# A change to a kernel

A Trainium2 kernel in Tile for eight cores. Each change is traced through the code before it is run; then its result is given, and at the end why.

## The reference

~~~python
import jax, jax.numpy as jnp
from jax import lax
import numpy as np
D_MODEL = 2048
BATCH = 1
SEQ = 512
DEPTH = 1
CHUNK = 64
FOX_HEADS = 8
FOX_HEAD_DIM = 128
FOX_WIDTH = FOX_HEADS * FOX_HEAD_DIM
Q_BLOCK = 128
FORGET_BIAS_INIT = 3.0
POOL_WINDOWS = (2, 4, 8, 16)
POOL_GROUPS = len(POOL_WINDOWS)
POOL_WIDTH = 1024
POOL_GROUP_DIM = POOL_WIDTH // POOL_GROUPS
N_BRANCHES = 2
IN_SPLITS = (
    FOX_WIDTH,
    2 * FOX_WIDTH,
    3 * FOX_WIDTH,
    3 * FOX_WIDTH + FOX_HEADS,
    3 * FOX_WIDTH + FOX_HEADS + POOL_WIDTH,
)
IN_COLS = 3 * FOX_WIDTH + FOX_HEADS + POOL_WIDTH + N_BRANCHES * D_MODEL
PEER_HEADS = 8
PEER_KEYS = 128
PEER_EXPERTS = PEER_KEYS * PEER_KEYS
PEER_QUERY_DIM = 256
PEER_HALF = PEER_QUERY_DIM // 2
PEER_TOPK = 16
PEER_TOKEN_BLOCK = 128
RMS_EPS = 1e-6
kernel_name = "hybrid_fox_pool_peer_block"
def rms_norm(x, g):
    xf = x.astype(jnp.float32)
    y = xf * lax.rsqrt(jnp.mean(xf * xf, axis=-1, keepdims=True) + RMS_EPS)
    return (y * g.astype(jnp.float32)).astype(x.dtype)
def forgetting_attention(q, k, v, log_f):
    seq = q.shape[2]
    c = jnp.cumsum(log_f, axis=-1)
    scale = FOX_HEAD_DIM ** -0.5
    outs = []
    for blk in range(seq // Q_BLOCK):
        q0 = blk * Q_BLOCK
        q1 = q0 + Q_BLOCK
        qb = q[:, :, q0:q1]
        kb = k[:, :, :q1]
        vb = v[:, :, :q1]
        logits = jnp.einsum('bhqd,bhkd->bhqk', qb, kb,
                            preferred_element_type=jnp.float32) * scale
        logits = logits + (c[:, :, q0:q1, None] - c[:, :, None, :q1])
        causal = jnp.arange(q0, q1)[:, None] >= jnp.arange(q1)[None, :]
        logits = jnp.where(causal, logits, -jnp.inf)
        p = jax.nn.softmax(logits, axis=-1)
        outs.append(jnp.einsum('bhqk,bhkd->bhqd', p.astype(v.dtype), vb))
    return jnp.concatenate(outs, axis=2)
def multiscale_pool(p, w_groups, scale):
    b, s, _ = p.shape
    pg = p.reshape(b, s, POOL_GROUPS, POOL_GROUP_DIM).astype(jnp.float32)
    csum = jnp.cumsum(pg, axis=1)
    pos = jnp.arange(s)
    outs = []
    for gi, w in enumerate(POOL_WINDOWS):
        cs = csum[:, :, gi]
        lagged = jnp.pad(cs, ((0, 0), (w, 0), (0, 0)))[:, :s]
        count = jnp.minimum(pos + 1, w).astype(jnp.float32)[None, :, None]
        outs.append((cs - lagged) / count - pg[:, :, gi])
    mixed = jnp.stack(outs, axis=2).astype(p.dtype)
    mixed = jnp.einsum('bsgc,gcd->bsgd', mixed, w_groups)
    return mixed.reshape(b, s, POOL_WIDTH) * scale
def peer(xn, w_query, sub_keys_1, sub_keys_2, expert_u, expert_v):
    b, s, d = xn.shape
    t = b * s
    xt = xn.reshape(t, d)
    q = (xt @ w_query).reshape(t, PEER_HEADS, PEER_QUERY_DIM).astype(jnp.float32)
    q1, q2 = q[..., :PEER_HALF], q[..., PEER_HALF:]
    s1 = jnp.einsum('thd,hkd->thk', q1, sub_keys_1.astype(jnp.float32))
    s2 = jnp.einsum('thd,hkd->thk', q2, sub_keys_2.astype(jnp.float32))
    v1, i1 = lax.top_k(s1, PEER_TOPK)
    v2, i2 = lax.top_k(s2, PEER_TOPK)
    cand = (v1[..., :, None] + v2[..., None, :]).reshape(t, PEER_HEADS, PEER_TOPK * PEER_TOPK)
    cand_idx = (i1[..., :, None] * PEER_KEYS + i2[..., None, :]).reshape(
        t, PEER_HEADS, PEER_TOPK * PEER_TOPK)
    top_s, top_pos = lax.top_k(cand, PEER_TOPK)
    expert_idx = jnp.take_along_axis(cand_idx, top_pos, axis=-1)
    gates = jax.nn.softmax(top_s, axis=-1).astype(xn.dtype)
    def token_block(args):
        xb, idx, g = args
        u = jnp.take(expert_u, idx, axis=0)
        a = jnp.einsum('thkd,td->thk', u, xb)
        hid = jax.nn.gelu(a) * g
        vsel = jnp.take(expert_v, idx, axis=0)
        return jnp.einsum('thk,thkd->td', hid, vsel)
    nb = t // PEER_TOKEN_BLOCK
    out = lax.map(token_block, (
        xt.reshape(nb, PEER_TOKEN_BLOCK, d),
        expert_idx.reshape(nb, PEER_TOKEN_BLOCK, PEER_HEADS, PEER_TOPK),
        gates.reshape(nb, PEER_TOKEN_BLOCK, PEER_HEADS, PEER_TOPK),
    ))
    return out.reshape(b, s, d)
def setup_float32(seed: int = 0) -> dict:
    key = jax.random.key(0)
    ks = jax.random.split(key, 20)
    f32 = jnp.float32
    def nrm(k, shape, std):
        return jax.random.normal(k, shape, f32) * std
    return {
        "x": nrm(ks[0], (BATCH, SEQ, D_MODEL), 1.0),
        "norm1_g": 1.0 + nrm(ks[1], (DEPTH, D_MODEL), 0.02),
        "w_in": nrm(ks[2], (DEPTH, D_MODEL, IN_COLS), D_MODEL ** -0.5),
        "forget_bias": FORGET_BIAS_INIT + nrm(ks[3], (DEPTH, FOX_HEADS), 0.5),
        "q_norm_g": 1.0 + nrm(ks[4], (DEPTH, FOX_HEAD_DIM), 0.02),
        "k_norm_g": 1.0 + nrm(ks[5], (DEPTH, FOX_HEAD_DIM), 0.02),
        "pool_group_w": nrm(ks[6], (DEPTH, POOL_GROUPS, POOL_GROUP_DIM, POOL_GROUP_DIM),
                            POOL_GROUP_DIM ** -0.5),
        "pool_scale": 1.0 + nrm(ks[7], (DEPTH, POOL_WIDTH), 0.02),
        "w_branch_attn": nrm(ks[8], (DEPTH, FOX_WIDTH, D_MODEL), FOX_WIDTH ** -0.5),
        "w_branch_pool": nrm(ks[9], (DEPTH, POOL_WIDTH, D_MODEL), POOL_WIDTH ** -0.5),
        "w_out": nrm(ks[10], (DEPTH, D_MODEL, D_MODEL), D_MODEL ** -0.5),
        "norm2_g": 1.0 + nrm(ks[11], (DEPTH, D_MODEL), 0.02),
        "peer_w_query": nrm(ks[12], (DEPTH, D_MODEL, PEER_HEADS * PEER_QUERY_DIM), D_MODEL ** -0.5),
        "peer_sub_keys_1": nrm(ks[13], (DEPTH, PEER_HEADS, PEER_KEYS, PEER_HALF), PEER_HALF ** -0.5),
        "peer_sub_keys_2": nrm(ks[14], (DEPTH, PEER_HEADS, PEER_KEYS, PEER_HALF), PEER_HALF ** -0.5),
        "peer_expert_u": nrm(ks[15], (DEPTH, PEER_EXPERTS, D_MODEL), D_MODEL ** -0.5),
        "peer_expert_v": nrm(ks[16], (DEPTH, PEER_EXPERTS, D_MODEL), PEER_HEADS ** -0.5),
    }
def reference_float32(x, norm1_g, w_in, forget_bias, q_norm_g, k_norm_g, pool_group_w, pool_scale,
              w_branch_attn, w_branch_pool, w_out, norm2_g, peer_w_query, peer_sub_keys_1,
              peer_sub_keys_2, peer_expert_u, peer_expert_v):
    b, s, _ = x.shape
    for l in range(DEPTH):
        h = rms_norm(x, norm1_g[l])
        proj = h @ w_in[l]
        q, k, v, fl, pin, gl = jnp.split(proj, IN_SPLITS, axis=-1)
        q = rms_norm(q.reshape(b, s, FOX_HEADS, FOX_HEAD_DIM), q_norm_g[l]).transpose(0, 2, 1, 3)
        k = rms_norm(k.reshape(b, s, FOX_HEADS, FOX_HEAD_DIM), k_norm_g[l]).transpose(0, 2, 1, 3)
        v = v.reshape(b, s, FOX_HEADS, FOX_HEAD_DIM).transpose(0, 2, 1, 3)
        log_f = jax.nn.log_sigmoid(fl.astype(jnp.float32)
                                   + forget_bias[l].astype(jnp.float32)).transpose(0, 2, 1)
        attn = forgetting_attention(q, k, v, log_f)
        y_attn = attn.transpose(0, 2, 1, 3).reshape(b, s, FOX_WIDTH) @ w_branch_attn[l]
        y_pool = multiscale_pool(pin, pool_group_w[l], pool_scale[l]) @ w_branch_pool[l]
        gates = jax.nn.sigmoid(gl.astype(jnp.float32)).astype(x.dtype).reshape(
            b, s, N_BRANCHES, D_MODEL)
        merged = gates[:, :, 0] * y_attn + gates[:, :, 1] * y_pool
        x = x + merged @ w_out[l]
        x = x + peer(rms_norm(x, norm2_g[l]), peer_w_query[l], peer_sub_keys_1[l],
                     peer_sub_keys_2[l], peer_expert_u[l], peer_expert_v[l])
    return x
_drawn_inputs = setup_float32
def setup_float32(seed=0):
    import zlib
    import numpy as np
    out = dict(_drawn_inputs(seed))
    spreads = {}
    factors = {'norm1_g': 2.707,
     'q_norm_g': 6.212,
     'k_norm_g': 5.889,
     'pool_scale': 9.072,
     'norm2_g': 8.0}
    for name, (base, spread) in spreads.items():
        noise = np.random.default_rng([zlib.crc32(name.encode()), seed]).standard_normal(out[name].shape)
        drawn = base * np.exp(spread * noise) if base else spread * noise
        out[name] = __import__('jax').numpy.asarray(drawn.astype(out[name].dtype))
    for name, factor in factors.items():
        out[name] = (out[name] * factor).astype(out[name].dtype)
    return out
def setup_inputs():
    return {k: jnp.asarray(v).astype(jnp.bfloat16) for k, v in setup_float32(0).items()}
def reference(**inputs):
    out = reference_float32(**{k: v.astype(jnp.float32) for k, v in inputs.items()})
    return jax.tree.map(lambda v: v.astype(jnp.bfloat16), out)
~~~

## The kernel

This version passes the check below. Parts that the changes do not touch are left out, as marked.

~~~python
import ml_dtypes
import numpy as np
import concourse.bass as bass
from concourse import mybir
BF = mybir.dt.bfloat16
F32 = mybir.dt.float32
I32 = mybir.dt.int32
U32 = mybir.dt.uint32
ACT = mybir.ActivationFunctionType
OP = mybir.AluOpType
AX = mybir.AxisListType.X
R8 = [list(range(8))]
C8 = ("core_a", "core_b", "hbm")
EPS = 1e-6
NT = 4
NSLOT = 25
RESERVE = 6
GPACE = 4
LPACE = 3
LAT = 0.2
WINDOWS = (2, 4, 8, 16)
PRIO = {
    "h": (3.269, 0.845, 3.291, 6.398),
    "forget": 1.472,
    "attn": (1.642, 2.567, 5.846, 3.079),
    "y": (2.457, 1.775, 4.556, 3.075),
    "o": (2.37, 2.616, 2.695, 6.408),
    "query": (2.109, 0.855, 2.663, 3.572),
    "norm": (5.097, 1.486, 3.074, 5.1),
    "x": 1.077,
    "out": 0.863,
    "e": (-0.141, 1.003, 3.069, 1.496),
    "p2": (5.1, 3.375, 5.12, 4.722),
    "mv": 6.225,
    "gather": 6.474,
    "prep": (0.863, 2.304, 2.643),
    "u": (2.36, 2.557, 6.772, 6.242, 4.123, 1.482, 2.912, 0.95),
    "p": (2.187, 2.686, 3.385, 3.821),
    "gates": (6.587, 8.684, 2.457, 9.675),
    "a": (8.657, 8.461, 8.101, 8.267),
}
VPRIO = {
    "chain": (-0.151, 0.873, 0.873, 1.632),
    "x": 8.943,
    "out": 2.515,
    "u": 8.481,
    "e": (1.462, 1.472, 1.482, 1.492),
    "p2": (1.297, 3.811, 1.123, 2.525),
    "prep": (5.413, 5.413, 5.413),
    "query": (4.113, 1.107, 8.613, 4.324),
    "norm": (2.879, 3.054, 5.865, 6.235),
    "p": (-0.151, -0.151, 7.802, -0.151),
    "gates": (2.119, 8.091, 7.811, 0.96),
}
ORDER = """
x0 cb x1 x2 wgt0 x3 wgt1 wbp wm0 wm1 wm2 wm4 wm6 wm5 cb2 cf
wgr wm3 wfl sk1 wo xo u0 sk0 wq u1 u2 u3 wba u4 u5 u6 u7
""".split()
def input_shard_spec():
    return {
        "w_branch_attn": (None, None, C8),
        "w_branch_pool": (None, None, C8),
        "w_out": (None, None, C8),
        "peer_w_query": (None, None, C8),
        "peer_sub_keys_1": (None, C8, None, None),
        "peer_sub_keys_2": (None, C8, None, None),
        "peer_expert_u": (None, C8, None),
        "forget_bias": (None, C8),
    }
def _consts():
    cb = np.zeros((128, 128 * 3 + 12 * 128 + 16 * 48 + 512), np.float32)
    q = np.arange(128)
    cb[:, 0:128] = np.eye(128)
    cb[:, 128:256] = np.where(q[None, :] <= q[:, None], 0.0, -1e30)
    cb[:, 256:384] = q[None, :]
    m = np.zeros((128, 3, 4, 128), np.float32)
    for g, w in enumerate(WINDOWS):
        for t in range(128):
            for tp in range(max(0, t - w + 1), t + 1):
                m[tp, 0, g, t] = 1.0 / min(t + 1, w)
                m[tp, 1, g, t] = 1.0 / w
            for tp in range(t - w + 1, 0):
                m[tp + 128, 2, g, t] = 1.0 / w
            m[t, 0, g, t] -= 1.0
            m[t, 1, g, t] -= 1.0
    cb[:, 384:1920] = m.reshape(128, -1)
    sel = np.zeros((16, 48), np.float32)
    sel[np.arange(16), np.arange(16) + 16] = 1.0
    cb[:, 1920:2688] = sel.reshape(1, -1)
    for r in range(12):
        cb[r, 2688 + 128 * (r // 3) : 2816 + 128 * (r // 3)] = 1.0
    cf = np.zeros((128, 168), np.float32)
    cf[:, 0:128] = (q[None, :] >= q[:, None]).astype(np.float32)
    cf[:, 128:144] = np.arange(16)[None, :]
    cf[:16, 144:160] = np.eye(16)
    cf[:, 160] = q
    bf = ml_dtypes.bfloat16
    return cb.astype(bf), cf
class Sched:
    def __init__(self):
        self.free = {}
        self.ev = {}
        self.res = {}
        self.thr = []
        self.lastx = 0.0
        self.n = 0
    def add(self, prio, gen, vprio=None):
        self.n += 1
        t = {"p": prio, "v": prio if vprio is None else vprio, "n": self.n, "g": gen, "r": 0.0, "q": None}
        self.thr.append(t)
        self._next(t, None)
    def _next(self, t, val):
        while True:
            try:
                t["q"] = t["g"].send(val)
            except StopIteration:
                self.thr.remove(t)
                return
            val = None
            k = t["q"][0]
            if k == "set":
                self.ev[t["q"][1]] = t["r"]
            elif k == "rel":
                self.res[t["q"][1]].append((t["r"], t["q"][2] if len(t["q"]) > 2 else 0))
            elif k == "prio":
                t["p"] = t["q"][1]
            else:
                return
    def run(self):
        while self.thr:
            moved = False
            for t in sorted(self.thr, key=lambda t: t["p"]):
                k = t["q"][0]
                if k == "w" and t["q"][1] in self.ev:
                    t["r"] = max(t["r"], self.ev[t["q"][1]])
                    self._next(t, None)
                    moved = True
                    break
                if k == "acq" and len(self.res[t["q"][1]]) > (t["q"][2]() if len(t["q"]) > 2 else 0):
                    pool = self.res[t["q"][1]]
                    tok = min(pool)
                    pool.remove(tok)
                    t["r"] = max(t["r"], tok[0])
                    self._next(t, tok[1])
                    moved = True
                    break
            if moved:
                continue
            best = None
            cand = []
            for t in self.thr:
                k, c = t["q"][0], t["q"][1]
                if k in ("w", "acq"):
                    continue
# ... lines 155 to 192 left out
def kernel(tc, ins, outs):
# ... lines 194 to 198 left out
    V = ins["peer_expert_v"][0]
    E = mybir.EngineType
    from contextlib import ExitStack
    es = ExitStack()
    with es:
        W = es.enter_context(tc.sbuf_pool(name="W", bufs=1))
        T = es.enter_context(tc.sbuf_pool(name="T", bufs=2))
        PS = es.enter_context(tc.psum_pool(name="PS", bufs=1))
        BIG = es.enter_context(tc.sbuf_pool(name="BIG", bufs=1))
        VB = es.enter_context(tc.sbuf_pool(name="VB", bufs=1))
        es.enter_context(tc.manual_schedule(engines={E.PE, E.DVE, E.Activation, E.Pool, E.SP}))
        sch = Sched()
        NB = {"g": 3, "t": 2, "a": 2, "po": 1}
        for k, n in NB.items():
            sch.res[k] = [(0.0, 0)] * n
        def ps(tag, shape, dt=F32, name=None):
            return PS.tile(shape, dt, tag=tag, name=name or tag, bufs=NB[tag])
        cb = W.tile([128, 3200], BF, name="cb")
        cf = W.tile([128, 168], F32, name="cf")
        d_cb = nc.inline_tensor(cb_np, name="cst_bf")
        d_cf = nc.inline_tensor(cf_np, name="cst_f")
        gr = W.tile([48, 128], BF, name="gr")
        wm = BIG.tile([128, 16, 512], BF, name="wm", offset=0)
        wgt = BIG.tile([128, 16, 2, 256], BF, name="wgt", offset=16384)
        hT = [BIG.tile([128, 16, 128], BF, name=f"hT{j}", offset=32768 + 4096 * j) for j in range(NT)]
        xts = [BIG.tile([128, 2048], BF, name=f"xt{j}", offset=49152 + 4096 * j) for j in range(NT)]
        wfl = W.tile([128, 16, 1], BF, name="wfl")
        fb = W.tile([128, 1], BF, name="fb")
        sk = W.tile([128, 2, 128], BF, name="sk")
        wgr = VB.tile([128, 8, 256], BF, name="wgr", offset=0)
        wbp = VB.tile([128, 8, 256], BF, name="wbp", offset=4096)
        xo = VB.tile([128, 4, 256], BF, name="xo", offset=8192)
        wgT = VB.tile([128, 8, 256], BF, name="wgT", offset=12288)
        wba = VB.tile([128, 8, 256], BF, name="wba", offset=32768)
        wp = VB.tile([128, 8, 256], BF, name="wp", offset=36864)
        wo = VB.tile([128, 16, 256], BF, name="wo", offset=40960)
        wq = VB.tile([128, 16, 256], BF, name="wq", offset=49152)
        xw = [W.tile([128, 16, 16], BF, name=f"xw{j}") for j in range(NT)]
        xz = W.tile([128, 16, 48], BF, name="xz")
        ones_bf = W.tile([128, 1], BF, name="ones_bf")
        ones_f = W.tile([128, 128], F32, name="ones_f")
        gT = W.tile([128, 44], F32, name="gT")
        xTo = W.tile([128, 4, 2, 128], BF, name="xTo")
        kyT = W.tile([128, 2, 128], BF, name="kyT")
        kT = W.tile([128, 512], BF, name="kT")
        vp = [W.tile([128, 256], BF, name=f"vp{j}") for j in range(NT)]
        ident = cb[:, 0:128]
        mask = cb[:, 128:256]
        iota128 = cb[:, 256:384]
        M = cb[:, 384:1920].rearrange("p (k g t) -> p k g t", k=3, g=4)
        sel48 = cb[:, 1920:2688].rearrange("p (t s) -> p t s", t=16)
        selc = cb[:12, 2688:3200].rearrange("r (b t) -> r b t", b=4)
        tri = cf[:, 0:128]
        iota16 = cf[:, 128:144]
        idf16 = cf[:16, 144:160]
        iota_p = cf[:, 160:161]
        crow = W.tile([12, 128], BF, name="crow")
        mhalf = W.tile([128, 1], F32, name="mhalf")
        niota = W.tile([128, 1], F32, name="niota")
        warm = W.tile([128, 1], F32, name="warm")
        loads = []
        def paced(lst, i, pace):
            if i >= pace:
                tc.add_manual_dep(
                    lst[i].ins,
                    lst[i - pace].ins.name,
                    mybir.DependencyInfo(mybir.DependencyClass.Sync, mybir.DependencyReason.DATA),
                    reason="pace",
                )
# ... lines 268 to 276 left out
        def ld_wm(i):
            return (f"wm{i}", 3.1, wm[:, :, 128 * i : 128 * i + 128], w_in[:, :, bass.ds(1024 * i + pid * 128, 128)])
        def ld_pool(g):
            return (
                f"wm{3 + g}",
                0.9,
                wm[:, :, 384 + 32 * g : 416 + 32 * g],
                w_in[:, :, bass.ds(3080 + 256 * g + pid * 32, 32)],
            )
        def ld_gate(s):
            return (f"wgt{s}", 3.2, wgt[:, :, s, :], w_in[:, :, bass.ds(4104 + 2048 * s + pid * 256, 256)])
        LD = [
            ("x0", 1.6, xts[0][:], ins["x"][0, 0:128, :]),
            ("cb", 0.4, cb[:, 0:384], d_cb[:, 0:384]),
            ("x1", 1.6, xts[1][:], ins["x"][0, 128:256, :]),
            ("wgr", 1.6, wgr[:], ins["pool_group_w"][0].rearrange("g (h p) d -> p (g h) d", p=128)),
            ("wbp", 1.6, wbp[:], ins["w_branch_pool"][0].rearrange("(a p) c -> p a c", p=128)),
            ("x2", 1.6, xts[2][:], ins["x"][0, 256:384, :]),
            ("x3", 1.6, xts[3][:], ins["x"][0, 384:512, :]),
            ld_gate(0),
            ld_gate(1),
            ("wfl", 0.9, wfl[:], w_in[:, :, bass.ds(3072 + pid, 1)]),
            ("cf", 0.4, cf[:], d_cf[:, :]),
        ]
        LD += [ld_wm(0), ld_wm(1), ld_wm(2)] + [ld_pool(g) for g in range(4)]
        LD += [
            ("cb2", 1.8, cb[:, 384:], d_cb[:, 384:]),
            ("wba", 1.6, wba[:], ins["w_branch_attn"][0].rearrange("(a p) c -> p a c", p=128)),
            ("wo", 3.2, wo[:], ins["w_out"][0].rearrange("(a p) c -> p a c", p=128)),
            ("xo", 0.8, xo[:], ins["x"][0].rearrange("(a p) d -> p a d", p=128)[:, :, bass.ds(pid * 256, 256)]),
            ("sk0", 0.3, sk[:, 0, :], ins["peer_sub_keys_1"][0, 0]),
            ("sk1", 0.3, sk[:, 1, :], ins["peer_sub_keys_2"][0, 0]),
            ("wq", 3.2, wq[:], ins["peer_w_query"][0].rearrange("(a p) c -> p a c", p=128)),
        ]
        LD = {one[0]: one for one in LD}
        names = []
        def load(name, cost, o, i):
            if len(names) >= LPACE:
                yield "w", names[-LPACE]
            yield "LD", cost, name
            names.append(name)
            loads.append(nc.sync.dma_start(out=o, in_=i))
            paced(loads, len(loads) - 1, LPACE)
        def th_load():
            for one in ORDER:
                if one in LD:
                    yield from load(*LD[one])
                else:
                    slot = yield "acq", "ur"
                    yield from load_u(int(one[1:]), slot)
        def rsqrt(dst, src, n, w):
            a = T.tile([128, w], F32, name=f"rsa{w}")
            h = T.tile([128, w], F32, name=f"rsh{w}")
            b = T.tile([128, w], I32, name=f"rsb{w}")
# ... lines 331 to 344 left out
        def exchange(dst, src, repeat=None, rearrange=None):
            with tc.collective(replica_groups=R8, shared_outs=[dst], sems=1) as cc:
                inc = cc.remote_dma_broadcast_einops(
                    dst, src, remote_sem=cc.sems[0], repeat=repeat, rearrange=rearrange
                )
                cc.wait_inc(cc.sems[0], inc, acquire=[dst])
        AG = "R p f -> S p R f"
# ... lines 352 to 357 left out
        def buf(slot, shape, name):
            return VB.tile(shape, BF, name=name, offset=4096 * slot)
        x2_open = [NT]
        def th_const():
# ... lines 362 to 367 left out
            nc.scalar.activation(warm[:], mhalf[:], ACT.Exp)
            yield "w", "cb"
            yield "acq", "t"
            yield "PE", 0.1
# ... lines 372 to 375 left out
            nc.vector.scalar_tensor_tensor(
                out=gT[:, 42:43], in0=gT[:, 40:41], scalar=128.0 ** -0.5, in1=gT[:, 41:42], op0=OP.mult, op1=OP.mult
            )
            yield "rel", "t"
            yield "set", "const"
        def th_h(j):
            xt = xts[j]
            yield "w", f"x{j}"
            yield "acq", "hh"
            slot = yield "acq", "v"
            yield "ACT", 1.9
            junk = buf(slot, [128, 2048], f"junk{j}")
            ss = T.tile([128, 1], F32, name="ss", bufs=4)
            nc.scalar.activation(junk[:], xt[:], ACT.Square, accum_out=ss[:])
            yield "rel", "v", slot
            yield "POOL", 0.7
            r1 = T.tile([128, 1], F32, name="r1", bufs=4)
            ra = T.tile([128, 1], F32, name="ra", bufs=4)
            nc.gpsimd.tensor_scalar(out=ra[:], in0=ss[:], scalar1=1.0 / 2048, scalar2=EPS, op0=OP.mult, op1=OP.add)
            nc.gpsimd.tensor_tensor(out=r1[:], in0=ra[:], in1=mhalf[:], op=OP.pow)
            yield "DVE", 0.7
            nc.vector.tensor_scalar(out=xt[:], in0=xt[:], scalar1=r1[:], scalar2=None, op0=OP.mult)
            yield "rel", "hh"
            yield "w", "const"
            for hf in range(2):
                hb = "tg"[hf]
                yield "acq", hb
                yield "PE", 0.7
                tp = ps(hb, [128, 8, 128], BF, name="h_tp")
                for i in range(8):
                    d0 = 128 * (8 * hf + i)
                    nc.tensor.transpose(tp[:, i, :], xt[:, d0 : d0 + 128], ident)
                if hf == 0 or j < 2:
                    yield "DVE", 1.2
                    nc.vector.tensor_tensor(
                        out=hT[j][:, 8 * hf : 8 * hf + 8, :],
                        in0=tp[:],
                        in1=gT[:, 8 * hf : 8 * hf + 8].unsqueeze(2).to_broadcast([128, 8, 128]),
                        op=OP.mult,
                    )
                else:
                    yield "ACT", 1.8
                    for i in range(8):
                        dt = 8 * hf + i
                        nc.scalar.activation(hT[j][:, dt, :], tp[:, i, :], ACT.Copy, scale=gT[:, dt : dt + 1])
                yield "rel", hb
            yield "set", f"h{j}"
        def th_forget():
            for j in range(NT):
                yield "w", f"h{j}"
            yield "w", "wfl"
            yield "w", "cf"
            yield "acq", "g"
            yield "PE", 1.7
            fp = ps("g", [128, 4], name="forget_fp")
            for j in range(NT):
                for dt in range(16):
                    nc.tensor.matmul(
                        fp[:, j : j + 1], lhsT=hT[j][:, dt, :], rhs=wfl[:, dt, :], start=(dt == 0), stop=(dt == 15)
                    )
            yield "DVE", 0.1
            xf = T.tile([128, 4], F32, name="xf", bufs=1)
            nc.vector.tensor_scalar(out=xf[:], in0=fp[:], scalar1=fb[:], scalar2=None, op0=OP.add)
            yield "rel", "g"
            yield "ACT", 3.0
            ab = T.tile([128, 4], F32, name="ab", bufs=1)
            nc.scalar.activation(ab[:], xf[:], ACT.Abs)
            nc.scalar.activation(ab[:], ab[:], ACT.Exp, scale=-1.0)
            nc.scalar.activation(ab[:], ab[:], ACT.Ln, bias=1.0)
            yield "DVE", 0.2
            sp = T.tile([128, 4], F32, name="sp", bufs=1)
            nc.vector.tensor_scalar(out=sp[:], in0=xf[:], scalar1=-1.0, scalar2=0.0, op0=OP.mult, op1=OP.max)
            nc.vector.tensor_tensor(out=sp[:], in0=sp[:], in1=ab[:], op=OP.add)
            yield "acq", "g"
            yield "PE", 0.8
            cp = ps("g", [128, 4], name="forget_cp")
            nc.tensor.matmul(cp[:], lhsT=tri, rhs=sp[:], start=True, stop=False)
            for i in range(3):
                nc.tensor.matmul(cp[:, i + 1 : 4], lhsT=ones_f[:], rhs=sp[:, 0 : 3 - i], start=False, stop=(i == 2))
            yield "DVE", 1.0
            parts = T.tile([128, 4, 3], BF, name="parts", bufs=1)
            rem = T.tile([128, 4], F32, name="rem", bufs=1)
            nc.vector.tensor_copy(parts[:, :, 0], cp[:])
            nc.vector.tensor_tensor(out=rem[:], in0=cp[:], in1=parts[:, :, 0], op=OP.subtract)
            nc.vector.tensor_copy(parts[:, :, 1], rem[:])
            nc.vector.tensor_tensor(out=rem[:], in0=rem[:], in1=parts[:, :, 1], op=OP.subtract)
            nc.vector.tensor_copy(parts[:, :, 2], rem[:])
            yield "rel", "g"
            yield "acq", "t"
            yield "PE", 0.1
            ct = ps("t", [12, 128], BF, name="forget_ct")
            nc.tensor.transpose(ct[:], parts[:].rearrange("p a b -> p (a b)"), ident)
            yield "DVE", 0.2
            nc.vector.tensor_copy(crow[:], ct[:])
            yield "rel", "t"
            yield "set", "crow"
        def th_prep_y():
            yield "w", "wgr"
            for g in range(4):
                yield "acq", "t"
                yield "PE", 0.3
                tp = ps("t", [128, 2, 256], BF, name="prep_y_tp")
                for dh in range(2):
                    for ch in range(2):
                        nc.tensor.transpose(
                            tp[:, dh, 128 * ch : 128 * ch + 128], wgr[:, 2 * g + ch, 128 * dh : 128 * dh + 128], ident
                        )
                yield "DVE", 0.7
                for dh in range(2):
                    nc.vector.tensor_scalar(
                        out=wgT[:, 2 * g + dh, :],
                        in0=tp[:, dh, :],
                        scalar1=gT[:, 32 + 2 * g + dh : 33 + 2 * g + dh],
                        scalar2=None,
                        op0=OP.mult,
                    )
                yield "rel", "t"
            yield "w", "wbp"
            for r2 in range(4):
                yield "acq", "g"
                yield "PE", 0.7
                pp = ps("g", [128, 2, 256], name="prep_y_pp")
                for rr in range(2):
                    r = 2 * r2 + rr
                    for dh in range(2):
                        for g in range(4):
                            nc.tensor.matmul(
                                pp[32 * g : 32 * g + 32, rr, :],
                                lhsT=wgT[:, 2 * g + dh, 32 * r : 32 * r + 32],
                                rhs=wbp[:, 2 * g + dh, :],
                                start=(dh == 0),
                                stop=(dh == 1),
                                tile_position=(0, 32 * g),
                            )
                yield "ACT", 0.5
                nc.scalar.copy(wp[:, 2 * r2 : 2 * r2 + 2, :], pp[:])
                yield "rel", "g"
            for i in (0, 1, 3):
                yield "rel", "v", i
            yield "set", "prep_y"
        def th_prep_o():
            yield "w", "xo"
            yield "acq", "t"
            yield "PE", 0.6
            tp = ps("t", [128, 4, 2, 128], BF, name="prep_o_tp")
            for j in range(NT):
                for ct in range(2):
                    nc.tensor.transpose(tp[:, j, ct, :], xo[:, j, 128 * ct : 128 * ct + 128], ident)
            yield "DVE", 1.1
            nc.vector.tensor_copy(xTo[:], tp[:])
            yield "rel", "t"
            yield "rel", "v", 2
            yield "set", "prep_o"
        def th_prep_q():
            yield "w", "sk1"
            yield "acq", "t"
            yield "PE", 0.2
            tp = ps("t", [128, 2, 128], BF, name="prep_q_tp")
            for i in range(2):
                nc.tensor.transpose(tp[:, i, :], sk[:, i, :], ident)
            yield "DVE", 0.4
            nc.vector.tensor_copy(kyT[:], tp[:])
            yield "rel", "t"
            yield "w", "wq"
            for dq in range(4):
                yield "DVE", 0.6
                for dt in range(4 * dq, 4 * dq + 4):
                    nc.vector.tensor_scalar(
                        out=wq[:, dt, :], in0=wq[:, dt, :], scalar1=gT[:, 16 + dt : 17 + dt], scalar2=None, op0=OP.mult
                    )
            yield "set", "prep_q"
        mps = {}
        th = {}
        def th_p(j):
            h = hT[j]
            yield "w", f"h{j}"
            yield "w", "wm0"
            yield "w", "wm1"
            yield "acq", "a"
            for d4 in range(0, 16, 8):
                yield "PE", 1.05
                if d4 == 0:
                    mps[j] = ps("a", [128, 256], name=f"stage_p_mp{j}")
                mp = mps[j]
                for dt in range(d4, d4 + 8):
                    nc.tensor.matmul(
                        mp[:], lhsT=h[:, dt, :], rhs=wm[:, dt, 0:256], start=(dt == 0), stop=(dt == 15)
                    )
            yield "set", f"pqk{j}"
            for i in range(2, 7):
                yield "w", f"wm{i}"
            yield "acq", "a"
            for d4 in range(0, 16, 8):
                yield "PE", 1.05
                if d4 == 0:
                    mv = ps("a", [128, 256], name=f"stage_p_mv{j}")
                for dt in range(d4, d4 + 8):
                    nc.tensor.matmul(
                        mv[:], lhsT=h[:, dt, :], rhs=wm[:, dt, 256:512], start=(dt == 0), stop=(dt == 15)
                    )
            yield "set", f"pm{j}"
            yield "ACT", 0.35
            nc.scalar.copy(vp[j][:], mv[:])
            yield "rel", "a"
            yield "set", f"vp{j}"
        def th_gates(j):
            h = hT[j]
            yield "w", f"h{j}"
            yield "w", "wgt0"
            if j:
                yield "w", f"gates{j - 1}"
            yield "acq", "g"
            for ct in range(4):
                yield "w", f"wgt{ct // 2}"
                yield "PE", 1.06
                if ct == 0:
                    gp_ = ps("g", [128, 4, 128], name=f"stage_gates{j}")
                for dt in range(16):
                    nc.tensor.matmul(
                        gp_[:, ct, :],
                        lhsT=wgt[:, dt, ct // 2, 128 * (ct % 2) : 128 * (ct % 2) + 128],
                        rhs=h[:, dt, :],
                        start=(dt == 0),
                        stop=(dt == 15),
                    )
            yield "acq", "th"
            yield "ACT", 0.5
            th[j] = T.tile([128, 512], BF, name="th", bufs=3)
            nc.scalar.activation(th[j][:], gp_[:].rearrange("p a b -> p (a b)"), ACT.Tanh, scale=0.5)
            yield "rel", "g"
            yield "set", f"gates{j}"
        x2T = {}
        cols = {}
        left = {"y": NT, "o": NT, "q": NT}
        def last(k):
            left[k] -= 1
            return left[k] == 0
        def th_chain(j):
            K = 128 * (j + 1)
            yield "w", f"pqk{j}"
            mp = mps[j]
            yield "acq", "qk"
            yield "ACT", 0.6
            s2 = T.tile([128, 2], F32, name="s2")
            jk = T.tile([128, 128], BF, name="jk", bufs=1)
            nc.scalar.activation(jk[:], mp[:, 0:128], ACT.Square, accum_out=s2[:, 0:1])
            nc.scalar.activation(jk[:], mp[:, 128:256], ACT.Square, accum_out=s2[:, 1:2])
            yield "DVE", 2.4
            rq = T.tile([128, 2], F32, name="rq")
            rsqrt(rq[:], s2[:], 128, 2)
            qk = T.tile([128, 2, 128], BF, name="qk")
            nc.vector.tensor_tensor(
# ... lines 628 to 639 left out
            qT = T.tile([128, 128], BF, name="qT", bufs=4)
# ... lines 641 to 646 left out
            yield "w", "crow"
            yield "w", "cb2"
            if j:
                yield "w", f"kT{j - 1}"
# ... lines 651 to 660 left out
            nm = T.tile([128, 1], F32, name="nm")
            nc.vector.reduce_max(nm[:], sp[:, :K], axis=AX, negate=True)
            yield "ACT", 0.2 + 0.1 * (j + 1)
            p = T.tile([128, 512], BF, name="p")
            sm = T.tile([128, 1], F32, name="sm")
# ... lines 666 to 668 left out
            rs = T.tile([128, 1], F32, name="rs")
# ... lines 670 to 677 left out
            pT = T.tile([128, 4, 128], BF, name="pT")
            nc.scalar.copy(pT[:, : j + 1, :], tp[:, : j + 1, :])
            yield "rel", "t"
            yield "w", "cb2"
            yield "w", f"vp{j}"
            if j:
# ... lines 684 to 702 left out
            pay = T.tile([128, 2, 128], BF, name="pay1", tag="pay", bufs=3)
# ... lines 704 to 710 left out
            yield "rel", "pay"
            yield "w", "wba"
            yield "w", "prep_y"
            yield "w", f"gates{j}"
            yield "prio", PRIO["y"][j]
            yield "acq", "y"
            yield "acq", "g"
            for s in range(2):
# ... lines 719 to 721 left out
                for ct in range(2):
                    for r in range(8):
                        nc.tensor.matmul(
                            yp[:, 2 * s + ct, :],
                            lhsT=(wba, wp)[s][:, r, 128 * ct : 128 * ct + 128],
                            rhs=rv[:, r, 128 * s : 128 * s + 128],
                            start=(r == 0),
# ... lines 729 to 733 left out
            t1 = T.tile([128, 512], BF, name="t1", bufs=1)
# ... lines 735 to 737 left out
            pay = T.tile([128, 256], BF, name="pay2", tag="pay", bufs=3)
# ... lines 739 to 749 left out
            yield "rel", "pay"
            yield "w", "wo"
            yield "w", "prep_o"
            yield "prio", PRIO["o"][j]
            yield "acq", "o"
            yield "acq", "g"
            for ct in range(2):
# ... lines 757 to 759 left out
                for dt in range(16):
                    nc.tensor.matmul(
                        xp[:, ct, :],
                        lhsT=wo[:, dt, 128 * ct : 128 * ct + 128],
                        rhs=rv2[:, dt // 2, 128 * (dt % 2) : 128 * (dt % 2) + 128],
                        start=(dt == 0),
# ... lines 766 to 770 left out
            pay = T.tile([128, 256], BF, name="pay3", tag="pay", bufs=3)
# ... lines 772 to 785 left out
            yield "X", 1.5
            x2 = buf(x2slot[j], [128, 8, 256], f"xx{j}")
            exchange(x2[:], pay[:], repeat=AG)
            yield "rel", "o"
            yield "rel", "pay"
            x2 = x2[:].rearrange("p r (c t) -> p (r c) t", c=2)
            x2T[j] = x2
            yield "set", f"x2{j}"
        x2slot = {}
        def th_x2free(j):
            for k in ("qb", "xw", "adone"):
                yield "w", f"{k}{j}"
            yield "rel", "v", x2slot[j]
        def th_query(j):
            yield "w", f"x2{j}"
            x2 = x2T[j]
            yield "w", "prep_q"
            yield "acq", "q"
            yield "acq", "g"
            for hf in range(2):
# ... lines 806 to 808 left out
                for dt in range(16):
                    nc.tensor.matmul(
                        qp[:, hf, :],
                        lhsT=wq[:, dt, 128 * hf : 128 * hf + 128],
                        rhs=x2[:, dt, :],
                        start=(dt == 0),
                        stop=(dt == 15),
# ... lines 816 to 820 left out
            qb = T.tile([128, 2, 128], BF, name="qb", bufs=1)
# ... lines 822 to 830 left out
            s = T.tile([128, 2, 128], F32, name="s", tag="tk", bufs=2)
            nc.scalar.copy(s[:], sps[:])
            yield "rel", "g"
            v = T.tile([128, 2, 16], F32, name="v")
            iu = T.tile([128, 2, 16], U32, name="iu")
            for hf in range(2):
                yield "DVE", 0.65
                if hf == 0:
                    s_ = T.tile([128, 2, 128], F32, name="s_", tag="tk", bufs=2)
# ... lines 840 to 848 left out
            fi = T.tile([128, 2, 16], F32, name="fi")
            nc.vector.tensor_copy(fi[:], iu[:])
            cand = T.tile([128, 16, 16], F32, name="cand", tag="tk", bufs=2)
# ... lines 852 to 859 left out
            ts = T.tile([128, 16], F32, name="ts")
            pu = T.tile([128, 16], U32, name="pu")
            cand2 = T.tile([128, 256], F32, name="cand2", tag="tk", bufs=2)
# ... lines 863 to 869 left out
            k12 = T.tile([128, 2, 16], U32, name="k12")
# ... lines 871 to 874 left out
            kf = T.tile([128, 2, 16], F32, name="kf")
            nc.vector.tensor_copy(kf[:], k12[:])
            eq = T.tile([128, 32, 16], BF, name="eq", tag="tk", bufs=2)
# ... lines 878 to 888 left out
            pay = T.tile([128, 4, 16], F32, name="payi")
# ... lines 890 to 893 left out
            nb = T.tile([128, 1], F32, name="nb")
# ... lines 895 to 898 left out
            ex = T.tile([128, 16], F32, name="ex")
            sm = T.tile([128, 1], F32, name="sm2")
            nc.scalar.activation(ex[:], ts[:], ACT.Exp, bias=nb[:], scale=rstd[:], accum_out=sm[:])
            yield "DVE", 0.3
            rs = T.tile([128, 1], F32, name="rs2")
# ... lines 904 to 907 left out
            rows = T.tile([16, 4, 8, 16], F32, name="rows", bufs=1)
# ... lines 909 to 915 left out
            c = T.tile([128, 4, 16], F32, name="cols", bufs=4)
            nc.vector.tensor_copy(c[:], tq[:])
            ei = T.tile([128, 16], I32, name="ei", bufs=4)
# ... lines 919 to 921 left out
            i2r = T.tile([16, 128], BF, name="i2r", bufs=4)
# ... lines 923 to 928 left out
        def th_norm2(j):
            yield "w", f"qb{j}"
            x2 = x2T[j]
            slot = yield "acq", "v"
            yield "ACT", 1.9
            sq = buf(slot, [128, 16, 128], f"sq{j}")
            nc.scalar.activation(sq[:], x2, ACT.Square)
            yield "acq", "g"
            yield "PE", 1.1
# ... lines 938 to 942 left out
            rstd = T.tile([128, 1], F32, name="rstd", bufs=4)
# ... lines 944 to 947 left out
            yield "DVE", 0.3
            nc.vector.tensor_copy(xw[j][:], x2[:, :, bass.ds(pid * 16, 16)])
            yield "set", f"xw{j}"
        vt = {}
        gath = []
        def th_gather():
            for n in range(16 * NT):
# ... lines 955 to 960 left out
                v = VB.tile([128, 2048], BF, name=f"v{n}", offset=4096 * slot)
# ... lines 962 to 971 left out
        U_OFF = [49152, 57344, 0, 8192, 32768, 40960, 16384, 24576]
        uT = {}
        ur = {}
        def load_u(ch, slot):
# ... lines 976 to 979 left out
            ur[ch] = (VB.tile([128, 16, 256], BF, name=f"ur{ch}", offset=16384 + 8192 * slot), slot)
# ... lines 981 to 987 left out
        def th_u():
            n = 0
            for ch in range(8):
# ... lines 991 to 997 left out
                else:
                    for j in range(NT):
                        yield "w", f"gates{j}"
                    yield "w", "crow"
                uT[ch] = None
# ... lines 1003 to 1008 left out
        def u_piece(ch, k, hf):
# ... lines 1010 to 1013 left out
            if uT[ch] is None:
                uT[ch] = BIG.tile([128, 2, 2048], BF, name=f"uT{ch}", offset=U_OFF[ch])
# ... lines 1016 to 1040 left out
        def th_a(j):
            yield "w", "U"
            yield "w", f"x2{j}"
            if j:
                yield "w", f"adone{j - 1}"
            x2 = x2T[j]
            slot = yield "acq", "v"
            asnd = buf(slot, [128, 8, 16, 16], f"asnd{j}")
            for gq in range(4):
                yield "acq", "a"
                for i in range(4):
# ... lines 1052 to 1055 left out
                    for dt in range(16):
                        nc.tensor.matmul(
                            ap_[:, i, :], lhsT=uT[dt // 2][:, dt % 2, e0 : e0 + 128], rhs=x2[:, dt, :],
                            start=(dt == 0), stop=(dt == 15),
                        )
# ... lines 1061 to 1083 left out
        def th_p2(j):
# ... lines 1085 to 1092 left out
            for tq in range(4):
# ... lines 1094 to 1102 left out
                if tq == 0:
                    p2s[j] = buf(p2slot[j], [128, 16, 128], f"p2{j}")
                p2 = p2s[j][:, 4 * tq : 4 * tq + 4, :]
                nc.scalar.activation(p2, bp[:], ACT.Abs, bias=niota[:])
                nc.scalar.activation(p2, p2, ACT.Relu, bias=1.0, scale=-1.0)
                yield "rel", "g"
            yield "acq", "H"
            yield "DVE", 0.9
            Hs[j] = T.tile([128, 16, 48], BF, name="H")
            nc.vector.tensor_tensor(
                out=Hs[j][:], in0=sel48, in1=cols[j][0][:, 2, :].unsqueeze(2).to_broadcast([128, 16, 48]), op=OP.mult
            )
            yield "set", f"p2{j}"
        def th_e(j):
            yield "w", f"ar{j}"
            yield "w", f"p2{j}"
            c, ei, i2r = cols[j]
            p2 = p2s[j]
            ar = arv[j][:].rearrange("p r (i t) -> p (r i) t", t=16)
            yield "acq", "e"
            asel = T.tile([128, 16], F32, name="asel")
            for tq in range(4):
                sch.add(PRIO["e"][j] + 0.01 * tq, e_piece(j, tq, asel, p2, ar, c), VPRIO["e"][j] + 0.01 * tq)
            for tq in range(4):
                yield "w", f"H{j}{tq}"
# ... lines 1128 to 1131 left out
        def e_piece(j, tq, asel, p2, ar, c):
# ... lines 1133 to 1135 left out
            for k in range(4):
                nc.tensor.matmul(ep[:, k, :], lhsT=p2[:, 4 * tq + k, :], rhs=ar[:, :, 4 * tq + k], start=True, stop=True)
            yield "DVE", 1.9
            q = slice(4 * tq, 4 * tq + 4)
            for k in range(4):
                t = 4 * tq + k
                jk = T.tile([128, 128], BF, name="jk2", bufs=1)
# ... lines 1143 to 1146 left out
            a = T.tile([128, 4], F32, name="ga", bufs=4)
# ... lines 1148 to 1195 left out
        def out_part(j, po):
            sch.thr[-1]["r"] = sch.free["PE"] + LAT
            yield "ACT", 0.4
            ob = T.tile([128, 256], BF, name="ob", tag="t1", bufs=1)
# ... lines 1200 to 1219 left out
        for j in range(NT):
            sch.add(PRIO["h"][j], th_h(j))
            sch.add(PRIO["p"][j], th_p(j), VPRIO["p"][j])
            sch.add(PRIO["gates"][j], th_gates(j), VPRIO["gates"][j])
            sch.add(PRIO["attn"][j], th_chain(j), VPRIO["chain"][j])
            sch.add(PRIO["query"][j], th_query(j), VPRIO["query"][j])
            sch.add(PRIO["norm"][j], th_norm2(j), VPRIO["norm"][j])
            sch.add(0, th_x2free(j))
            sch.add(PRIO["a"][j], th_a(j))
            sch.add(PRIO["e"][j], th_e(j))
            sch.add(PRIO["p2"][j], th_p2(j), VPRIO["p2"][j])
        sch.add(PRIO["forget"], th_forget())
        sch.add(PRIO["prep"][0], th_prep_y(), VPRIO["prep"][0])
        sch.add(PRIO["prep"][1], th_prep_o(), VPRIO["prep"][1])
        sch.add(PRIO["prep"][2], th_prep_q(), VPRIO["prep"][2])
        sch.add(PRIO["gather"], th_gather())
        sch.add(PRIO["mv"], th_mv())
        sch.add(PRIO["u"][0], th_u())
        sch.run()
~~~

## The check

Each version is built for the chip and then run in the instruction-level simulator with its race detector on. The run must end, and the outputs must be finite and agree with the reference within bounds. A version can fail by a data race, a semaphore race, a deadlock, NaN or inf, wrong values, a read of memory that it has not written, or a refusal by the build. The simulator fills memory that was never written with NaN and refuses most reads of bytes that still belong to an earlier tile. Tile gives a tile its slot at its first write; tiles of one tag take their slots in the order in which the code first writes them, while other ready work may be reordered; a deadlock over slots is found when the kernel is built.

## Change 1, to the kernel above

~~~diff
--- before.py
+++ after.py
@@ -20,41 +20,41 @@
 LAT = 0.2
 WINDOWS = (2, 4, 8, 16)
 PRIO = {
-    "h": (3.269, 0.845, 3.291, 6.398),
-    "forget": 1.472,
-    "attn": (1.642, 2.567, 5.846, 3.079),
-    "y": (2.457, 1.775, 4.556, 3.075),
-    "o": (2.37, 2.616, 2.695, 6.408),
-    "query": (2.109, 0.855, 2.663, 3.572),
-    "norm": (5.097, 1.486, 3.074, 5.1),
-    "x": 1.077,
-    "out": 0.863,
-    "e": (-0.141, 1.003, 3.069, 1.496),
-    "p2": (5.1, 3.375, 5.12, 4.722),
-    "mv": 6.225,
-    "gather": 6.474,
-    "prep": (0.863, 2.304, 2.643),
-    "u": (2.36, 2.557, 6.772, 6.242, 4.123, 1.482, 2.912, 0.95),
-    "p": (2.187, 2.686, 3.385, 3.821),
-    "gates": (6.587, 8.684, 2.457, 9.675),
-    "a": (8.657, 8.461, 8.101, 8.267),
+    "h": (5.734, 5.049, 7.099, 2.476),
+    "forget": -0.269,
+    "attn": (-1.636, 2.595, 5.306, 7.271),
+    "y": (7.865, 7.166, 7.383, 8.512),
+    "o": (5.055, 3.76, 5.945, 2.593),
+    "query": (2.224, 2.307, 2.297, 2.84),
+    "norm": (1.519, 1.529, 1.539, 1.549),
+    "x": 6.059,
+    "out": 2.301,
+    "e": (0.547, 5.459, 5.469, 5.479),
+    "p2": (7.176, 7.84, 2.559, 1.529),
+    "mv": 4.89,
+    "gather": 3.383,
+    "prep": (2.233, 1.227, 2.641),
+    "u": (2.632, 0.755, 4.111, 4.15, 2.98, 3.721, 1.539, 5.045),
+    "p": (0.756, 2.045, 2.301, 2.569),
+    "gates": (7.186, 2.022, 2.032, 1.663),
+    "a": (7.82, 8.818, 8.224, 7.82),
 }
 VPRIO = {
-    "chain": (-0.151, 0.873, 0.873, 1.632),
-    "x": 8.943,
-    "out": 2.515,
-    "u": 8.481,
-    "e": (1.462, 1.472, 1.482, 1.492),
-    "p2": (1.297, 3.811, 1.123, 2.525),
-    "prep": (5.413, 5.413, 5.413),
-    "query": (4.113, 1.107, 8.613, 4.324),
-    "norm": (2.879, 3.054, 5.865, 6.235),
-    "p": (-0.151, -0.151, 7.802, -0.151),
-    "gates": (2.119, 8.091, 7.811, 0.96),
+    "chain": (-1.606, 7.432, 0.557, 1.644),
+    "x": 7.176,
+    "out": 2.012,
+    "u": 5.582,
+    "e": (1.929, 1.929, 1.929, 1.686),
+    "p2": (5.449, 5.459, 6.046, 1.452),
+    "prep": (3.283, 2.651, -1.636),
+    "query": (7.385, -1.144, 7.061, 2.291),
+    "norm": (5.592, -1.427, 9.061, 2.579),
+    "p": (0.765, 1.559, 0.501, 0.765),
+    "gates": (0.4, 1.519, 1.519, 1.519),
 }
 ORDER = """
-x0 cb x1 x2 wgt0 x3 wgt1 wbp wm0 wm1 wm2 wm4 wm6 wm5 cb2 cf
-wgr wm3 wfl sk1 wo xo u0 sk0 wq u1 u2 u3 wba u4 u5 u6 u7
+x0 wgr cb x3 wbp sk1 x2 wgt0 x1 wgt1 wfl wm0 wm6 cf wba wm1
+wm3 sk0 wm5 wm2 wm4 cb2 xo u0 wo u1 wq u2 u3 u4 u5 u6 u7
 """.split()
 def input_shard_spec():
     return {
~~~

### Trace

1. The diff, hunk by hunk.
 - `PRIO`: every value changes. It sets the thread order in `Sched`, and therefore the code order of PE, ACT, DVE and Pool work. `h` becomes (5.734, 5.049, 7.099, 2.476) and `prep[0]` becomes 2.233.
 - `VPRIO`: every value changes. It is the second priority passed to `sch.add`; `prep[0]` is 3.283.
 - `ORDER`: the sequence of `nc.sync.dma_start` calls changes. It now begins `x0 wgr cb x3 wbp sk1`, where it began `x0 cb x1 x2`. `wba` and `wgr` move forward. `wq`, `wo` and `u0`..`u7` are rearranged.
 - No shape, tag, offset, semaphore or bank expression changes.

2. Names in `ORDER`. The new list has x0..x3, wgr, wbp, wba, cb, cb2, cf, sk0, sk1, wfl, wgt0, wgt1, wm0..wm6, xo, wo, wq and u0..u7. That is 22 names from `LD` with wm0..wm6 counted as seven, plus the eight u loads. Every `LD` entry appears once, so no `yield "w"` loses its load.

3. Can the new order deadlock on the `ur` ring? `load_u` places a chunk at `16384 + 8192 * slot`. `wba` starts at 32768, so slots 0 and 1 fit in front of it. With four slots the loader can first stop at u4, until an earlier chunk releases a slot.
 - Before u2 the list holds all x, wm, wgt, wba, wo, wq, wfl, cf and cb2 loads. Chunks 0 to 3 go to BIG offsets 49152, 57344, 0 and 8192, over the x and wm bytes. Everything their earlier users load is issued before u2.
 - Chunks 4 and 5 cover hT, and 6 and 7 cover wgt. The printed branch waits for `gates{j}` and `crow`. Fourth-gate progress needs a `th` token from a y stage, which needs `wba` and `prep_y`; both inputs are now loaded before u0.
 The printed loads close no cycle. The bodies of `th_u`, `u_piece` and `load_u` are partly left out.

4. Can the PSUM tokens jam? `th_p(j)` takes one `a` for `mp`, then another for `mv`. With two tokens, p0 and p1 can each hold one.
 - The `mp` token has to come back through the chain after the squares and scaling; that release is in left-out lines.
 - `th_chain(j)` reads `mp` before it reaches `yield "w", "crow"`, so the printed part puts no wait on all of `h` ahead of that read.
 - `attn` priorities rise with j and `p` priorities rise with j, so chain 0 leads, with -1.636.
 Nothing printed shows a jam. `run` is partly left out, so this is not proved for all tokens.

5. Moved readers of loads. Which threads rely on `cb` or on `gT` without waiting for them?
 - `th_h` has `yield "w", "const"` before its transposes, so the new order of h tiles does not matter there.
 - `th_prep_o` waits only on `xo`, which sits near the end of the list, far behind `cb`.
 - `th_prep_q` waits on `sk1`, now sixth, three loads behind `cb`. It uses `ident` there, and uses `gT` only after `wq`, which is late.
 - `th_prep_y` begins `yield "w", "wgr"` and has no wait on `cb` or `const`. Its PE work reads `ident`, which is `cb[:, 0:128]`, and its DVE work reads `scalar1=gT[:, 32 + 2 * g + dh : 33 + 2 * g + dh]`.
 Before the change `wgr` came after `cb`, all x, all gate weights and all wm0..wm2. Now it comes one place ahead of `cb`.

6. First question: is `cb` issued before the first `prep_y` transpose? The first three loads pass `if len(names) >= LPACE` without waiting. The load costs look like bytes over bandwidth: x0 is 128 x 2048 x 2 = 524288 bytes for 1.6, and wgr is 128 x 2048 x 2 = 524288 for 1.6; `cb[:, 0:384]` is 98304 bytes for 0.4.
 With one load stream, x0 ends near 1.6, wgr near 3.2 and cb near 3.6, plus the same latency. The cb load can start when wgr's transfer ends, so its `dma_start` probably precedes the transpose in code. In that case Tile's tracked dependency makes the transpose wait, and `ident` is good. The exact choice is in the left-out part of `run`.

7. Second question: does `th_const` write `gT` before `prep_y` reads it? `th_const` waits `yield "w", "cb"`, then takes `t`, then has `yield "PE", 0.1`. The tile `gT` has 44 columns, and its visible instruction combines columns 40 and 41 into 42; the transposed `gr` fills columns 0 to 41 in left-out lines following that PE step. No other printed thread writes `gT`.
 Times relative to wgr's event at 0:
 - `prep_y`, g = 0: `t` token free (two exist), PE from 0 to 0.3, DVE ready at about 0.5 with `LAT = 0.2`.
 - `th_const`: cb event at 0.4, PE to 0.5, DVE ready at about 0.7.
 - `th_h(0)`: x0 at -1.6, ACT 1.9, Pool 0.7, so its DVE step comes at roughly 1.4. It does not occupy DVE at 0.5.
 The `prep_y` scaling is ready on an idle DVE about 0.2 before the constant copy. A schedule by start time places `tensor_scalar(... scalar1=gT[:, 32:33])` in code ahead of the first write of `gT`.

8. Could something repair that order? Tile orders a read after a write that comes earlier in code. A read that comes first in code gets no dependency on the later write; the later write would wait for the read instead. The engines are scheduled manually, so the DVE sequence follows the generators.
 The only rescue would be `run` preferring the constant thread over an earlier-ready step, through priority or a slack window. Those lines, and the priority given to `th_const`, are left out. With `wgr` ahead of `cb`, no printed line enforces the order.

9. The consequence for later trips. At g = 1 and g = 3 the columns 34..35 and 38..39 are read after further PE steps, probably once `gT` is written. The first trip, columns 32 and 33, suffices: `wgT` slices 0 and 1 feed `prep_y_pp`, `wp`, and then the y stage of every token. `gT` is a W tile used by nobody earlier, so the bytes were never written.

10. Weighing. Ring order, load names and BIG reuse show no printed fault. The riskiest access is the DVE read of `gT[:, 32:33]` in `th_prep_y`, which waits only for `wgr`, now loaded ahead of `cb`. The arithmetic puts it before the producing copy, with the left-out selection in `run` as the remaining doubt. The forecast is a read of memory not yet written, met at that scaling.

Verdict before the run: it reads memory that it has not written, or goes out of bounds (chance of passing: 27 in 100).

### Result

The version produced NaN or inf.

~~~text
concourse.bass_interp.WorkerFailure: Worker process crashed during simulation: 1 (exit code 1), 2 (exit code 1), 3 (exit code 1), 4 (exit code 1), 5 (exit code 1), 6 (exit code 1), 7 (exit code 1), 8 (exit code 1)
Worker 1 raised bass_rust.NonfiniteError: prep_q_tp_217 has 16384 nan elements, 50%
(The other workers' errors are in this exception's `raised`, and on stderr.)
~~~

## Trying a fix

The message counts 16384 NaN elements, 50%, in prep_q_tp_217. That PSUM tile has 128 x 2 x 128 = 32768 elements, so 16384 is one transposed key block. th_prep_q waits only for sk1, then transposes sk[:, 0, :] and sk[:, 1, :]. The new ORDER puts sk1 sixth and sk0 eighteenth, so the i = 0 transpose can stand in the code before the sk0 DMA; Tile then adds no wait and memory never written is read. The early sk1 in ORDER sets it off. A repair can supply a wait for sk0 in th_prep_q, which keeps the new ORDER. The same slip stands in th_prep_y, which reads ident and gT behind wgr alone, and in th_prep_q; these two and th_prep_o get a wait for const.

~~~diff
--- before.py
+++ after.py
@@ -471,4 +471,5 @@
             yield "set", "crow"
         def th_prep_y():
+            yield "w", "const"
             yield "w", "wgr"
             for g in range(4):
@@ -515,4 +516,5 @@
             yield "set", "prep_y"
         def th_prep_o():
+            yield "w", "const"
             yield "w", "xo"
             yield "acq", "t"
@@ -528,4 +530,6 @@
             yield "set", "prep_o"
         def th_prep_q():
+            yield "w", "const"
+            yield "w", "sk0"
             yield "w", "sk1"
             yield "acq", "t"
~~~

Both key loads and the gT copy now precede their readers in code, so Tile orders them. No cycle follows: const needs only cb and one t token, and sk0 is loaded before u0, ahead of any ur stall. The waits take no space. The risk is that the new priorities hide another early reader, or that the shifted schedule meets a slot or token jam in left-out lines; that weighs less than the clear match with 50%. Chance of passing: 80 in 100.

The patched version passed the check.

The run confirms that the patched version passes; it was not run on a chip. The patch cures the `sk0` read and keeps the whole change. No run tested the `sk0` wait or the `const` waits alone, and none separates the new `ORDER` from the new priorities as what set the fault off. In `th_prep_o` a wait for `cb` would do, and early transposes can no longer be placed before `th_const` ends. "const needs only cb and one t token" guesses at left-out lines of `th_const`.

## Why change 1 failed

Tile orders a read only after writes that stand earlier in the code, and a `yield "w"` on one load's name says nothing about a load that `ORDER` lists later, even one into the same tile. The kernel before the change also listed `sk1` before `sk0`; only its schedule, partly left out, protected the read.

On a chip (not run), `kyT` would likewise be copied from leftover SBUF bytes in place of `peer_sub_keys_1`.

The trace in hindsight. The trace foresaw a failure through unwritten memory, which the run reported as NaN, but steps 7 to 10 blamed `gT` in `th_prep_y`. Whether that read also came too early stays open, since it rests on guessed timings and the left-out part of `run`; the patched version closes it with a wait for `const`.

Step 5 passed over the real cause: it looked at `th_prep_q` and checked `ident` and `gT`, but not the other half of `sk`.

Step 2 is false in "That is 22 names from `LD`": there are 25. Step 10 is false in "The riskiest access is the DVE read of `gT[:, 32:33]`": the one behind the reported NaN is the PE read of `sk[:, 0, :]`.

To carry over. When a change reorders loads, check for each reader that every load of the bytes it reads is either waited for or listed before a load that it waits for.
